# A change to a kernel

A Trainium2 kernel in raw Bass. Each change is traced through the code before it is run; then its result is given, and at the end why.

## The inputs

From the reference program:

~~~python
D_MODEL = 1024
BATCH = 1
SEQ = 512
DEPTH = 1
CONV_CH = D_MODEL
CONV_WIDTH = 31
N_HEADS = 16
HEAD_DIM = 64
ATTN_DIM = N_HEADS * HEAD_DIM
DILATION_GROUPS = ((128, 1), (512, 4), (2048, 16))
ATTN_BLOCK = 128
D_FF = 2816
FFN_CONV_WIDTH = 3
EPS = 1e-6
SPLITS = (2 * CONV_CH, 2 * CONV_CH + ATTN_DIM, 2 * CONV_CH + 2 * ATTN_DIM, 2 * CONV_CH + 3 * ATTN_DIM)
IN_COLS = 2 * CONV_CH + 3 * ATTN_DIM + 2 * D_MODEL
DEPTH_2 = 2
CHUNK = 64
Q_BLOCK = 128
N_MIXERS = 3
HEAD_DIM_2 = D_MODEL // N_HEADS
INNER = N_HEADS * HEAD_DIM_2
IDX_HEADS = 8
IDX_DIM = 64
TOPK_MAX = 256
DIFF_HEADS = N_HEADS // 2
DIFF_DIM = HEAD_DIM_2
ROPE_THETA = 10000.0
LN_EPS = 1e-5
RMS_EPS = 1e-5
ALPHA = (2.0 * DEPTH_2) ** 0.25
BETA = (8.0 * DEPTH_2) ** -0.25
A_IN = 4 * INNER + IDX_HEADS * IDX_DIM + IDX_HEADS + IDX_DIM
B_IN = 4 * INNER
C_IN = 4 * INNER
_drawn_inputs = setup_inputs
def setup_inputs(seed=0):
    out = dict(first_inputs(seed))
    for name, value in second_inputs(seed + 1).items():
        if name != "x":
            out[name + "_2"] = value
    return out
def setup_inputs(seed=0):
    import zlib
    import numpy as np
    out = dict(_drawn_inputs(seed))
    spreads = {}
    factors = {'gate_b': 8.0, 'conv_b': 3.847, 'q_norm_g': 3.914, 'k_norm_g': 3.407, 'ffn_conv_b': 3.867}
    for name, (base, spread) in spreads.items():
        noise = np.random.default_rng([zlib.crc32(name.encode()), seed]).standard_normal(out[name].shape)
        drawn = base * np.exp(spread * noise) if base else spread * noise
        out[name] = __import__('jax').numpy.asarray(drawn.astype(out[name].dtype))
    for name, factor in factors.items():
        out[name] = (out[name] * factor).astype(out[name].dtype)
    return out
~~~

## The kernel

This version passes the check below. Parts that the changes do not touch are left out, as marked.

~~~python
from contextlib import ExitStack
import math
import numpy as np
import concourse.bass as bass
from concourse import mybir
ALU = mybir.AluOpType
ACT = mybir.ActivationFunctionType
F32 = mybir.dt.float32
F32R = mybir.dt.float32r
I32 = mybir.dt.int32
P = 128
S = 512
D = 1024
KT = D // P
NT = S // P
# ... lines 16 to 97 left out
    slots, before = [], []
# ... lines 99 to 120 left out
        for sem, value, at in tokens:
# ... lines 122 to 125 left out
    def run(self, fn, after=(), cost=0.1):
# ... lines 127 to 131 left out
    def silent(self, fn, after=(), cost=0.0):
# ... lines 133 to 149 left out
class Block:
    def __init__(self, nc, ctx, io):
# ... lines 152 to 156 left out
        def at(name, kib, shape, dt=F32):
            return nc.alloc_sbuf_tensor_at(name, [P] + shape, dt, offset=base + int(kib * K))
# ... lines 159 to 163 left out
            self.w_lo.append(at(f"w_lo{3 + i}", a + 4, [CHUNK], F32R))
        self.x_hi = at("x_hi", 44, [KT, S], F32R)
        self.x_lo = at("x_lo", 60, [KT, S], F32R)
        self.r0 = at("r0", 76, [KT, S])
        self.r0v = at("r0v", 76, [PAIRS, NT, P])
        self.r1 = at("r1", 92, [KT, S])
        self.r1v = at("r1v", 92, [PAIRS, NT, P])
        self.gates = at("gates", 108, [2 * KT, S])
        self.hid_hi = [at("hid0_hi", 108, [KT, S], F32R), self.x_hi]
        self.hid_lo = [at("hid0_lo", 124, [KT, S], F32R), self.x_lo]
        self.o_hi = at("o_hi", 108, [KT, S], F32R)
        self.o_lo = at("o_lo", 124, [KT, S], F32R)
        self.qi_both = [[at(f"qi_both{c}{a}", 108 + 4 * c + 2 * a, [S], F32R) for a in range(2)] for c in range(4)]
        self.ki_both = at("ki_both", 124, [S], F32R)
        self.ki_lo = at("ki_lo", 126, [S], F32R)
        self.score = at("score", 128, [1152])
        self.turned = [at(f"turned{s}", 136 + 2 * s, [S]) for s in range(2)]
        self.idle = [at(f"idle{s}", a, [S]) for s, a in enumerate((156, 158, 160, 162, 164, 133))]
        self.pad_lo = at("pad_lo", 156, [4, S + PAD])
        self.pad_hi = at("pad_hi", 140 - 8.5, [4, S + PAD])
        self.a_hi = at("a_hi", 140, [KT, S], F32R)
        self.a_lo = at("a_lo", 156, [KT, S], F32R)
        self.q_both = [[at(f"q_both{s}{a}", 140 + 8 * s + 2 * a, [S], F32R) for a in range(2)] for s in range(2)]
        self.k_both = [[at(f"k_both{s}{a}", 144 + 8 * s + 2 * a, [S], F32R) for a in range(2)] for s in range(2)]
        self.k_lo = [at(f"k_lo{s}", 36 + 2 * s, [S], F32R) for s in range(2)]
        self.pt_hi = at("pt_hi", 156, [1280], F32R)
# ... lines 190 to 197 stand in the diff
        self.soft = at("soft", 180, [1280])
        self.ident_r = at("ident_r", 185, [P], F32R)
        self.never_r = at("never_r", 185.5, [P], F32R)
        self.never = at("never", 186, [P])
        self.half = [at(f"half{s}", 184 + 2 * s, [S]) for s in range(2)]
        self.cos = at("cos", 184, [S])
        self.sin = at("sin", 186, [S])
        self.alibi = [at(f"alibi{s}", 188 + 2 * s, [S]) for s in range(2)]
        self.stick = at("stick", 188, [1280])
        self.select = at("select", 188, [1280])
        self.tmp = [at(f"tmp{s}", 192 + 2 * s, [S]) for s in range(2)]
        self.shift = [at(f"shift{k}", 188 + k, [HALF]) for k in range(KT)]
        self.vec = at("vec", 196, [NVEC])
        self.ident = at("ident", 198, [P])
        self.tri = at("tri", 198.5, [P], F32R)
        self.full = at("full", 199, [P], F32R)
        self.small = at("small", 199.5, [384])
        self.ext = [at(f"ext{s}", 201 + 2 * s, [S]) for s in range(3)]
        assert 207 * K <= 212832
        self.n_small = 0
        self.rope_set = [(self.raw[j], self.turned[j], self.ext[1 + j]) for j in range(2)] + [self.idle[0:3], self.idle[3:6]]
        psum = [Bank(ctx.enter_context(nc.psum_tensor(f"bank{i}", [P, S], F32))) for i in range(8)]
        self.psum = psum
        self.ring = psum[0:7]
        self.sbank = psum[3:5]
        self.tbank = psum[5:7]
# ... lines 224 to 245 left out
        self.now = 0.0
# ... lines 247 to 250 left out
    def load(self, slot, out, in_, after=()):
# ... lines 252 to 258 left out
    def mm(self, out, lhsT, rhs, start, stop, after=(), signal=False, resumed=False):
        def fn(e):
            return e.matmul(out, lhsT, rhs, start=start, stop=stop, skip_group_check=resumed)
        cost = max(out.shape[-1], P) / 2400 * (1 if lhsT.dtype == F32R else 4)
        return self.pe.run(fn, after, cost) if signal else self.pe.silent(fn, after, cost)
    def turn(self, out, in_, ident, after=(), signal=False):
        def fn(e):
            return e.transpose(out, in_, ident)
        return self.pe.run(fn, after, 0.107) if signal else self.pe.silent(fn, after, 0.107)
    def a_op(self, out, in_, func, after=(), **kw):
        return self.act.run(lambda e: e.activation(out, in_, func, **kw), after, 0.07 + size(out) * 0.00086 + 0.09 * len(kw))
    def v_copy(self, out, in_, after=()):
        return self.dve.run(lambda e: e.tensor_copy(out, in_), after, 0.07 + size(out) * 0.0008)
    def v_tt(self, out, a, b, op, after=()):
# ... lines 273 to 278 left out
    def v_stt(self, out, a, s, b, op0, op1, after=()):
        return self.dve.run(lambda e: e.scalar_tensor_tensor(out, a, s, b, op0, op1), after, 0.07 + size(out) * 0.00115)
    def v_fill(self, out, value, after=()):
        return self.dve.run(lambda e: e.memset(out, value), after, 0.07 + size(out) * 0.0006)
    def p_tt(self, out, a, b, op, after=()):
        return self.pool.run(lambda e: e.tensor_tensor(out, a, b, op), after, 0.06 + size(out) * 0.00225)
    def p_ts(self, out, a, s1, s2, op0, op1, after=()):
        return self.pool.run(lambda e: e.tensor_scalar(out, a, s1, s2, op0, op1), after, 0.06 + size(out) * 0.0012)
    def tt(self, out, a, b, op, after=()):
        ready = through(after)
        by_dve = max(self.dve.time, ready) + size(out) * 0.00106
        by_pool = max(self.pool.time, ready) + size(out) * 0.00225
        return (self.v_tt if by_dve < by_pool else self.p_tt)(out, a, b, op, after)
# ... lines 292 to 311 left out
    def bank_soon(self):
        while all(b.open or b.pending or through(b.free) > self.pe.time for b in self.ring):
# ... lines 314 to 320 left out
    def start(self, steps, time=None):
        self.resume(self.pe.time if time is None else time, steps)
    def resume(self, time, steps):
        self.now = time
# ... lines 325 to 343 left out
    def know(self, table, key):
        while key not in table:
            yield 0.3
        return table[key]
# ... lines 348 to 368 left out
    def loads(self):
        while self.n_dma < len(self.plan):
            c = self.n_dma
            if c >= 3:
                yield [(yield from self.know(self.chunk_hi, c - 3))] + (yield from self.know(self.chunk_lo, c - 3))
# ... lines 374 to 379 left out
        after = [self.chunk_hi[c - 3]] + self.chunk_lo[c - 3] if c >= 3 else []
        self.chunk_in[c] = self.load(f"w{s}", self.w_raw[s][:, 0:w], self.io["weights"][c, :, 0:w], after)
        self.n_dma += 1
    def splits(self):
        while self.n_split < len(self.plan):
            c = self.n_split
            after = [(yield from self.know(self.chunk_in, c))]
            if self.slots[c] >= 3:
                scores, weights = yield from self.know(self.phase_done, more_slots(self.plan[c])[0])
                after += yield from self.know(scores if self.slots[c] in AFTER_SCORES else weights, HEADS - 1)
            if self.slot_before[c] is not None:
                after.append((yield from self.know(self.chunk_done, self.slot_before[c])))
            yield after
            self.n_split += 1
            self.start(self.split(c, after), self.now)
        self.n_streams -= 1
    def split(self, c, after):
        s = self.slots[c]
        w = chunk_width(self.plan[c])
        raw, hi, lo = self.w_raw[c % 3][:, 0:w], self.w_hi[s][:, 0:w], self.w_lo[s][:, 0:w]
        self.chunk_hi[c] = self.a_op(hi, raw, ACT.Copy, after)
        yield [self.chunk_hi[c]]
        for n in range(2):
            part = slice(w // 2 * n, w // 2 * (n + 1))
            behind = self.pool.time > self.now + 1.0 and self.dve.time < self.now + 0.3
            tok = (self.v_tt if behind else self.p_tt)(lo[:, part], raw[:, part], hi[:, part].bitcast(F32), ALU.subtract,
# ... lines 406 to 420 left out
    def unit(self, c, b, k, hi, lo, ready, last, signal=False):
# ... lines 422 to 424 left out
        self.mm(b.ap[:, :], wh[:, sl], hi(k), k == 0, False, ready(k) + [w_hi])
        self.mm(b.ap[:, :], wh[:, sl], lo(k), False, False)
        return self.mm(b.ap[:, :], wl[:, sl], hi(k), False, last, w_lo, signal=last or signal)
    def tiles(self, keys, hi, lo, ready, evict, n_k=KT):
        for key in keys:
# ... lines 430 to 434 left out
            for k in range(n_k):
                last = k == n_k - 1
                tok = self.unit(c, b, k, hi, lo, ready, last)
                if last:
# ... lines 439 to 441 left out
    def two_tiles(self, keys, hi, lo, ready, evict, n_k=KT, known=None, late=(), may=None, used=None):
# ... lines 443 to 449 left out
        for k in range(n_k - 1):
            while known is not None and k not in known and self.in_heads:
                yield "idle"
            for c, b in zip(cs, bs):
                tok = self.unit(c, b, k, hi, lo, ready, False, used is not None and c == cs[-1])
# ... lines 455 to 458 left out
        for key in late:
# ... lines 460 to 465 left out
            for k in range(n_k - 1):
                self.unit(cs[-1], bs[-1], k, hi, lo, ready, False)
# ... lines 468 to 471 left out
        for key, c, b in zip(list(keys) + list(late), cs, bs):
            tok = self.unit(c, b, n_k - 1, hi, lo, ready, True)
# ... lines 474 to 478 left out
    def half_tiles(self, keys, hi, lo, ready, evict):
        cs = [self.take(key) for key in keys]
        for half in range(2):
            cols = slice(HALF * half, HALF * (half + 1))
            for key, c in zip(keys, cs):
# ... lines 484 to 487 left out
                for k in range(KT):
                    sl = slice(k * P, (k + 1) * P)
                    self.mm(out, wh[:, sl], hi(k)[:, cols], k == 0, False, ready(k) + [self.got(self.chunk_hi, c)])
                    self.mm(out, wh[:, sl], lo(k)[:, cols], False, False)
                    last = k == KT - 1
                    tok = self.mm(out, wl[:, sl], hi(k)[:, cols], False, last, self.got(self.chunk_lo, c), signal=last)
                    if last:
# ... lines 495 to 507 left out
        return self.a_op(out, src, ACT.Identity, after, scale=scale[:, t:t + 1])
    def values(self, name, ready, v_all, out_ready, scale, own=()):
        for half in range(2):
            moved, banks = [], []
            for c4 in range(4):
                c = self.take((name, 4 * half + c4))
                for j in range(2):
                    k = 2 * c4 + j
                    for t in range(NT):
# ... lines 517 to 522 left out
                        end = j == 1 and t == NT - 1
# ... lines 524 to 526 left out
                        if k == KT - 1:
# ... lines 528 to 533 left out
                            if t == NT - 1:
# ... lines 535 to 538 left out
    def value_unit(self, c, j, k, t, b, ready, signal):
        wh, wl = self.w_hi[self.slots[c]], self.w_lo[self.slots[c]]
        cols = slice(j * S, (j + 1) * S)
        toks = slice(t * P, (t + 1) * P)
        last = k == KT - 1
        x_hi, x_lo = self.x_hi[:, k, toks], self.x_lo[:, k, toks]
        self.mm(b.ap[:, :], x_hi, wh[:, cols], k == 0, False, ready + [self.got(self.chunk_hi, c)])
        self.mm(b.ap[:, :], x_lo, wh[:, cols], False, False)
        return self.mm(b.ap[:, :], x_hi, wl[:, cols], False, last, self.got(self.chunk_lo, c), signal=last or signal)
    def half_values(self, name, x_ready, v_all):
# ... lines 549 to 551 left out
        for n, order in enumerate(orders):
            banks = {}
            for k, half, t in order:
# ... lines 555 to 561 left out
                end = k % 2 == 1 and t == NT - 1
# ... lines 563 to 565 left out
                if k == KT - 1:
# ... lines 567 to 573 left out
                    if t == NT - 1:
# ... lines 575 to 577 left out
    def column_sums(self, b, col, acc, start, last, after, tiles=range(NT)):
        for t in tiles:
            ends = t == tiles[-1]
            tok = self.mm(b.ap[:, col + t:col + t + 1], acc[:, t * P:(t + 1) * P], self.ones, start and t == tiles[0],
                          last and ends, after if t == tiles[0] else (), signal=last and ends)
        return tok
    def rsqrt(self, m, y, t, ready):
        tok = self.v_ts(y.bitcast(I32), m.bitcast(I32), -0.5, MAGIC, ALU.mult, ALU.add, [ready])
        for _ in range(3):
            tok = self.v_tt(t, y, y, ALU.mult, [tok])
            tok = self.v_stt(t, t, -0.5, m, ALU.mult, ALU.mult, [tok])
            tok = self.v_stt(y, t, 1.5, y, ALU.add, ALU.mult, [tok])
        return tok
    def spread(self, b, y, after, tiles=range(NT)):
        for t in tiles:
            ends = t == tiles[-1]
            tok = self.mm(b.ap[:, t * P:(t + 1) * P], y[:, t:t + 1].to_broadcast([P, P]), self.ident[:, :], t == tiles[0],
                          ends, after, signal=ends)
        return tok
    def rms(self, acc, ready, eps, y):
        yield ready
        b = yield from self.bank_soon()
        tok = self.column_sums(b, 0, acc, True, True, ready)
        yield [tok]
        m, t = self.stat_m, self.stat_t
        tok = self.v_ts(m, b.ap[:, 0:NT], 1.0 / D, eps, ALU.mult, ALU.add, [tok])
        b.release([tok])
        tok = self.rsqrt(m, y, t, tok)
# ... lines 606 to 608 left out
    def parts(self, hi, lo, src, ready, after=(), scale=None):
        ready = list(ready) + list(after)
        yield ready
        if scale is None:
            t_hi = self.a_op(hi, src, ACT.Copy, ready)
            yield [t_hi]
            t_lo = self.tt(lo, src, hi.bitcast(F32), ALU.subtract, ready + [t_hi])
        else:
            t_hi = self.a_op(hi, src, ACT.Identity, ready, scale=scale)
            yield [t_hi]
            t_lo = self.v_stt(lo, src, scale, hi.bitcast(F32), ALU.mult, ALU.subtract, ready + [t_hi])
        return [t_hi, t_lo]
    def stacked(self, tiles, src, ready, scale=1.0, low=None, slot=0):
# ... lines 622 to 627 left out
        toks = list(his)
        for a in range(2):
            yield [his[a]]
            hi = tiles[a][own[a], :]
            if low is not None:
                toks.append(self.load(f"both{slot}{a}", tiles[a][own[1 - a], :].bitcast(F32), hi.bitcast(F32), ready + [his[a]]))
            lo = tiles[a][own[1 - a], :] if low is None else low[own[a], :]
            toks.append(self.v_stt(lo, src[own[a], :], by[a], hi.bitcast(F32), ALU.mult, ALU.subtract, ready + [his[a]]))
        return toks
# ... lines 637 to 642 left out
    def constants(self):
# ... lines 644 to 650 left out
        self.row_min = [self.cols(NT) for _ in range(2)]
        self.row_sum = [self.cols(NT) for _ in range(2)]
        self.row_inv = [self.cols(NT) for _ in range(2)]
        self.top8 = [self.cols(8) for _ in range(NT)]
        self.wi = self.cols(NT * IDX_HEADS)
# ... lines 656 to 665 left out
    def load_x(self, j, after=()):
        return self.load(f"x{j}", self.r1[:, 2 * j:2 * j + 2, :], self.io["x"][:, 2 * j:2 * j + 2, :], after)
    def first_norm(self):
# ... lines 669 to 694 left out
        def tile(k):
            x, g = self.r1[:, k, :], self.v("norm1_g", k)
            hi, lo = self.x_hi[:, k, :], self.x_lo[:, k, :]
            ready = [x_in[k], g_in]
            t_hi = self.a_op(hi, x, ACT.Identity, ready, scale=g)
            t_lo = self.v_stt(lo, x, g, hi.bitcast(F32), ALU.mult, ALU.subtract, ready + [t_hi])
            self.h_ready[k] = [t_hi, t_lo]
        def weights(c, half):
            cols = slice(half * S, (half + 1) * S)
            raw, hi, lo = self.w_raw[c][:, cols], self.w_hi[c][:, cols], self.w_lo[c][:, cols]
            ready = [early[(c, half)]]
            t_hi = self.a_op(hi, raw, ACT.Copy, ready)
            t_lo = self.v_tt(lo, raw, hi.bitcast(F32), ALU.subtract, ready + [t_hi])
# ... lines 708 to 724 left out
        def squares():
            sums[0] = self.a_op(acc[:, :], self.r1[:, 0, :], ACT.Square, [x_in[0]])
            for k in range(1, KT):
                sq = self.tmp[k % 2][:, :]
                after = [x_in[k], (yield from self.know(sums, max(k - 2, 0)))]
                yield after
                t = self.a_op(sq, self.r1[:, k, :], ACT.Square, after)
                self.start(add(k, sq, t), self.now)
# ... lines 733 to 736 left out
        def add(k, sq, t):
            yield [t]
            before = yield from self.know(sums, k - 1)
            sums[k] = self.tt(acc[:, :], acc[:, :], sq, ALU.add, [before, t])
# ... lines 741 to 743 left out
        def norm():
            tok = yield from self.know(sums, KT - 1)
# ... lines 746 to 760 left out
    def glu_evict(self, key, b, tok):
# ... lines 762 to 766 left out
        wide = yield from self.know(self.wide_ready, "h")
        th = self.tmp[c % 2][:, :]
        free = (yield from self.know(self.glu_done, c - 2)) if c >= 2 else wide
# ... lines 770 to 775 left out
        t = self.v_stt(th, th, 1.0, vb.ap[:, :], ALU.add, ALU.mult, [t, vtok])
# ... lines 777 to 779 left out
    def conv(self):
# ... lines 781 to 783 left out
        for c in range(KT):
# ... lines 785 to 788 left out
            last = [None, None]
            for w in range(TAPS):
# ... lines 791 to 793 left out
                if w == 0:
                    last[0] = self.v_ts(out, src, tap, self.v("conv_b", c), ALU.mult, ALU.add,
                                        self.glu_done[c] + [self.conv_w_ready] + self.pads_ready)
                elif w == 1:
                    last[1] = self.v_ts(out, src, tap, None, ALU.mult, after=odd_free)
                else:
                    last[w % 2] = self.v_stt(out, src, tap, out, ALU.mult, ALU.add, [last[w % 2]])
                yield
            done = self.v_tt(even, even, odd[:, :], ALU.add, last)
# ... lines 803 to 806 left out
    def conv_square(self, c, even, acc, done):
# ... lines 808 to 815 left out
        self.conv_sq = self.p_tt(acc, acc, sq, ALU.add, [t, self.conv_sq])
# ... lines 817 to 823 left out
    def gate_evict(self, key, b, tok):
# ... lines 825 to 829 left out
        after = [tok] + (yield from self.know(self.wide_ready, "h"))
# ... lines 831 to 838 left out
    def head_columns(self, kind, pp):
# ... lines 840 to 842 left out
        for half in range(2):
            c = self.take((kind, pp, half))
            wh, wl = self.w_hi[self.slots[c]], self.w_lo[self.slots[c]]
            for n in range(2):
# ... lines 847 to 850 left out
                for i in range(4):
                    k = 4 * half + i
                    cols = slice(2 * P * i, 2 * P * (i + 1))
                    for j in range(2):
                        last = k == KT - 1
                        signal = last and j == 1 or n == 1 and i == 3 and j == 1
                        toks = slice((2 * n + j) * P, (2 * n + j + 1) * P)
                        out = b.ap[:, 2 * P * j:2 * P * (j + 1)]
                        x_hi, x_lo = self.x_hi[:, k, toks], self.x_lo[:, k, toks]
                        again = j == 1
                        self.mm(out, x_hi, wh[:, cols], k == 0 and j == 0, False, self.h_ready[k] + [self.got(self.chunk_hi, c)],
                                resumed=again)
                        self.mm(out, x_lo, wh[:, cols], False, False, resumed=again)
                        tok = self.mm(out, x_hi, wl[:, cols], False, last, self.got(self.chunk_lo, c), signal=signal,
                                      resumed=again)
# ... lines 866 to 873 left out
    def head_rows(self, kind, pp, n, b, tok):
# ... lines 875 to 880 left out
        t2 = self.a_op(sq, b.ap[:, :], ACT.Square, [tok] + free)
# ... lines 882 to 885 left out
        t3 = self.dve.run(lambda e: e.tensor_reduce(m[:, 8 * n:8 * n + 8], src, mybir.AxisListType.X, ALU.add), [t2] + self.norm_done,
                          0.07 + S * 0.00106)
        self.square_free[n] = [t3]
        if n == 0:
            self.first_rows = [t1, t3]
            return
        inv2 = self.h_inv2.rearrange("p (t o) -> p t o", o=1).to_broadcast([P, NT, 4])
        inv = self.h_inv.rearrange("p (t o) -> p t o", o=1).to_broadcast([P, NT, 4])
        m3, y3 = m.rearrange("p (t h) -> p t h", t=NT), y.rearrange("p (t h) -> p t h", t=NT)
        tok = self.v_stt(m3, m3, 1.0 / 64, inv2, ALU.mult, ALU.mult, self.first_rows + [t3] + self.wide_ready["h"])
        tok = self.v_ts(m, m, 1e-6, None, ALU.add, after=[tok])
        tok = self.rsqrt(m, y, w, tok)
        tok = self.v_tt(y3, y3, inv, ALU.mult, [tok])
        done = []
        for i in range(2):
            part = raw[:, S * i:S * (i + 1)].rearrange("p (h d) -> p h d", d=64)
            scale = y[:, 8 * i:8 * i + 8].rearrange("p (h o) -> p h o", o=1).to_broadcast([P, 8, 64])
            done.append(self.tt(part, part, scale, ALU.mult, [tok, t1] + self.first_rows))
        self.norm_done = done
        toks = []
        for a in range(2):
            toks += yield from self.turn_rows(2 * pp + a, j, a, done)
        self.turned_rows[j] = toks
    def turn_rows(self, p, j, a, ready):
        yield ready + (yield from self.slot_free(p))
        b = yield from self.bank_soon()
        for t in range(NT):
            tok = self.turn(b.ap[:, t * P:(t + 1) * P], self.tok_raw[j][:, t, a * P:(a + 1) * P], self.ident[:, :], ready,
                            signal=t == NT - 1)
        self.start(self.turned_pair(p, j, b, tok), self.now)
        return [tok]
    def turned_pair(self, p, j, b, tok):
        g = self.neg_q_g if j == 0 else self.v("k_norm_g")
        toks = yield from self.stacked_pair(p, j, b.ap, [tok, self.q_g_ready], g)
        b.release(toks)
        self.half_ready[(p, j)] = toks
        if (p, 1 - j) in self.half_ready:
            self.qk_ready[p] = self.half_ready[(p, 0)] + self.half_ready[(p, 1)]
    def slot_free(self, p):
        return (yield from self.know(self.s_done, 2 * p - 3)) if p >= 2 else []
    OFF = (0, 128, 384, 768)
    KOFF = (0, 512, 1024, 896)
    def score_tile(self, h, i, b, off, start, signal):
# ... lines 929 to 933 left out
        self.mm(out, q[:, rows], k[:, 0:n], start, False)
        return self.mm(out, q[r, rows], k_lo[r, 0:n], False, True, signal=signal)
    def soft_min(self, h, i, b, off, tok):
# ... lines 937 to 942 left out
        def fn(e):
            return e.tensor_tensor_reduce(pr, src, bias, 1.0, 3e38, ALU.add, ALU.min, low)
# ... lines 945 to 950 left out
    def scores_a(self, h):
# ... lines 952 to 956 left out
        t3 = self.soft_min(h, 3, b0, 0, k3)
        b0.release([t3])
# ... lines 959 to 962 left out
        t2 = self.soft_min(h, 2, b1, 0, k2)
# ... lines 964 to 966 left out
        def steps():
            for i, t in ((3, t3), (2, t2), (0, t0)):
# ... lines 969 to 971 left out
    def scores_b(self, h):
# ... lines 973 to 980 left out
        def steps():
            yield [t1]
            yield from self.know(self.exps[h], 0)
# ... lines 984 to 990 left out
            for i in (0, 3, 1, 2):
                pr = self.prob[s][:, self.OFF[i]:self.OFF[i] + P * (i + 1)]
                ready[i] = self.p_ts(pr, pr, self.row_inv[s][:, i:i + 1], 0.0, ALU.mult, ALU.add, [inv, self.exps[h][i]])
            self.p_ready[h] = ready
        self.start(steps())
    def turn_keys(self, h, j, b, off, signal):
        ready = self.got(self.p_ready, h)
        for i in range(j, NT):
            src = self.prob[h % 2][:, self.OFF[i] + j * P:self.OFF[i] + (j + 1) * P]
            n = off + (i - j) * P
            tok = self.turn(b.ap[:, n:n + P], src, self.ident[:, :], [ready[i]], signal=signal and i == NT - 1)
        return tok
    def turn_parts(self, h, b, a, n, tok, js):
        hi, lo = self.pt_hi[:, a:a + n], self.pt_lo[:, a:a + n]
        after = [tok] + self.pv_done.get(h - 1, [])
# ... lines 1006 to 1010 left out
        t2 = self.v_tt(lo, b.ap[:, 0:n], hi.bitcast(F32), ALU.subtract, after + [t])
# ... lines 1012 to 1032 left out
    def split_v(self, p, v_all):
        after = (yield from self.know(self.v_ready, p)) + self.pv_done.get(2 * p - 1, [])
        yield after
        his, toks = [], []
        for a in range(2):
            src = v_all[:, p, :, 64 * a:64 * a + 64]
            hi = self.v_hl[:, :, a, 64 * a:64 * a + 64]
            lo = self.v_hl[:, :, a, 64 * (1 - a):64 * (1 - a) + 64]
            his.append((hi, lo, src, self.a_op(hi, src, ACT.Copy, after)))
        for hi, lo, src, t in his:
            yield [t]
            toks += [t, self.tt(lo, src, hi.bitcast(F32), ALU.subtract, after + [t])]
        self.v_split[p] = toks
    def weigh(self, h, hi, lo, ready, b):
# ... lines 1047 to 1050 left out
        for j in order:
# ... lines 1052 to 1054 left out
            self.mm(out, self.v_hl[:, j, a, :], hi[:, o:o + n], j == 0, False, ready(j))
            last = j == order[-1]
            tok = self.mm(out, self.v_hl[:, j, a, :], lo[:, o:o + n], False, last, signal=last)
        self.pv_done[h] = [tok]
        b.pending = True
        def steps():
# ... lines 1061 to 1068 left out
            t2 = self.v_tt(out[own, :], b.ap[own, :], half[own, :], ALU.add, [t] + after)
# ... lines 1070 to 1116 left out
    def heads(self, v_all, *amounts):
        b0, b1 = self.sbank
        t0, t1 = self.tbank
        def weights(h):
            if all((h, j) in self.pt_ready for j in range(NT)) and h // 2 in self.v_split:
                return [t for j in range(NT) for t in self.pt_ready[(h, j)]] + self.v_split[h // 2]
# ... lines 1123 to 1143 left out
    def may_score(self, h):
        bias = [self.bias(h, i)[1] for i in range(NT)]
# ... lines 1146 to 1151 left out
    def first_mixers(self):
# ... lines 1153 to 1174 left out
        def pads():
            toks = []
            for c in range(4):
                toks += yield from self.pad_known(c)
            return toks
# ... lines 1180 to 1202 left out
    def first_o(self, p):
        h_used = yield from self.know(self.h_used, p)
        self.os_ready[p] = yield from self.parts(self.x_hi[:, p, :], self.x_lo[:, p, :], self.r1[:, p, :], self.o_ready[p],
                                                 h_used)
    def attn_evict(self, key, b, tok):
        g = KT + key[1]
        after = [tok, (yield from self.know(self.gate_ready, g))]
        yield after
        gt = self.gates[:, self.gate_slot[g], :]
        t = self.v_stt(gt, gt, 1.0, b.ap[:, :], ALU.add, ALU.mult, after)
        b.release([t])
        self.y_b[key[1]] = t
    def first_out(self):
        x_in = [self.load_x(j, self.got(self.os_ready, 2 * j) + self.got(self.os_ready, 2 * j + 1)) for j in range(4)]
        a_ready = {}
        def conv_norm():
# ... lines 1219 to 1222 left out
            for k in range(KT):
# ... lines 1224 to 1227 left out
                self.start(conv_silu(k, t), self.now)
                yield 1.45
        def conv_silu(k, t):
            r = self.r0[:, k, :]
            th = self.ext[k % 2][:, :]
            after = [t] + ((yield from self.know(th_free, k - 2)) if k >= 2 else [])
# ... lines 1234 to 1236 left out
            t = self.v_stt(r, th, 1.0, r, ALU.add, ALU.mult, [t, t2])
            th_free[k] = [t]
            a_ready[k] = yield from self.parts(self.a_hi[:, k, :], self.a_lo[:, k, :], r, [t], self.pv_done[HEADS - 1])
# ... lines 1240 to 1246 left out
        def conv_evict(key, b, tok):
            c = key[1]
            ga, gb = self.gates[:, self.gate_slot[c], :], self.gates[:, self.gate_slot[KT + c], :]
            t = self.v_stt(ga, ga, 1.0, b.ap[:, :], ALU.add, ALU.mult, [tok, self.gate_ready[c]])
            b.release([t])
            t = self.v_stt(gb, gb, 2.0, ga, ALU.mult, ALU.add, [t, (yield from self.know(self.y_b, c))])
            m_ready[c] = yield from self.parts(self.x_hi[:, c, :], self.x_lo[:, c, :], gb, [t], [o_used])
# ... lines 1254 to 1258 left out
        def out_evict(key, b, tok):
            c = key[1]
            x = self.r1[:, c, :]
            t = self.v_stt(x, b.ap[:, :], 0.25, x, ALU.mult, ALU.add, [tok, x_in[c // 2]])
# ... lines 1263 to 1265 left out
            self.start(square(c, x, t), self.now)
            self.h2_ready[c] = yield from self.parts(self.a_hi[:, c, :], self.a_lo[:, c, :], x, [t], a_used, self.v("norm2_g", c))
        def square(c, x, t):
# ... lines 1269 to 1271 left out
            else:
                before = yield from self.know(self.sq_tok, c - 1)
                t2 = self.a_op(sq, x, ACT.Square, [t, before])
                yield [t2]
                self.sq_tok[c] = self.v_tt(acc, acc, sq, ALU.add, [t2, before])
# ... lines 1277 to 1282 left out
    def feed_forward(self):
        wide = self.ext[0][:, :]
        def norm():
            tok = yield from self.know(self.sq_tok, KT - 1)
# ... lines 1287 to 1294 left out
        def up_evict(key, b, tok):
# ... lines 1296 to 1300 left out
            after = [tok] + (yield from self.know(self.wide_ready, "h2"))
            if i >= 2:
                after += yield from self.know(buf_free, i - 2)
# ... lines 1304 to 1309 left out
            t = self.v_stt(u[:, 2:S], z[:, 0:S - 2], self.v("ffn_w0", n), u[:, 2:S], ALU.mult, ALU.add, [t])
            t = self.v_stt(u[:, 1:S], z[:, 0:S - 1], self.v("ffn_w1", n), u[:, 1:S], ALU.mult, ALU.add, [t])
# ... lines 1312 to 1314 left out
            val = yield from self.know(z_used, i)
# ... lines 1316 to 1319 left out
            t2 = self.v_stt(th, th, 1.0, u, ALU.add, ALU.mult, [t2])
# ... lines 1321 to 1323 left out
            toks = yield from self.parts(self.hid_hi[g % 2][:, j, :], self.hid_lo[g % 2][:, j, :], prod, [t2],
                                         down_used.get(g - 2, []))
            hid_ready[(g, j)] = toks
            buf_free[i] = toks
        def down_evict(key, b, tok):
            g, c = key[1], key[2]
            x = self.r1[:, c, :]
            t = self.v_stt(x, b.ap[:, :], 0.5, x, ALU.mult, ALU.add, [tok, self.sum_ready[c]])
            b.release([t])
            self.sum_ready[c] = t
            if g == len(GROUPS) - 1:
                self.x_ready[c] = yield from self.parts(self.x_hi[:, c, :], self.x_lo[:, c, :], x, [t], down_used[1])
# ... lines 1336 to 1359 left out
    def rope(self, j, b, tok, scale, rows):
# ... lines 1361 to 1371 left out
        t2 = self.p_tt(sh[r, :], sh[r, :], self.sin[r, :], ALU.mult, [moved, self.sin_in])
        yield [t1, t2]
        return self.v_tt(out[r, :], out[r, :], sh[r, :], ALU.add, [t1, t2])
    def index_evict(self, key, b, tok):
        kind, c = key
        if kind == "qi":
            j = (1, 2, 3, 0)[c]
            if j == 0:
                yield from self.know(self.qi_ready, "ki")
            t = yield from self.rope(j, b, tok, 1.0, P)
            toks = yield from self.stacked(self.qi_both[c], self.rope_set[j][2], [t] + self.hid_used)
            self.rope_free[j] = toks
            self.qi_ready[c] = toks
# ... lines 1385 to 1387 left out
        self.start(self.index_weights(wcol, tw), self.now)
# ... lines 1389 to 1392 left out
        t2 = self.a_op(self.ki_both[64:128, :], src, ACT.Copy, [t] + self.hid_used)
        yield [t1]
        hi = self.ki_both[0:64, :].bitcast(F32)
        t3 = self.v_tt(self.ki_lo[0:64, :], src, hi, ALU.subtract, [t, t1] + self.hid_used)
        t4 = self.v_tt(self.ki_lo[64:128, :], src, hi, ALU.subtract, [t, t1])
        self.rope_free[0] = [t2, t4]
        self.qi_ready["ki"] = [t1, t2, t3, t4]
    def index_weights(self, wcol, tw):
        yield [tw]
        wb = yield from self.bank_soon()
        for q in range(NT):
            done = self.turn(wb.ap[:, 64 * q:64 * q + 64], wcol[64:128, q * P:(q + 1) * P], self.ident[64:128, 64:128], [tw],
                             signal=q == NT - 1)
        yield [done]
        for q in range(NT):
# ... lines 1408 to 1411 left out
    def index_scores(self):
        t0 = self.v_fill(self.score[:, :], 0.0, self.hid_used)
        for i in range(1, NT):
            a = self.SOFF[i] + P * i
            t0 = self.v_fill(self.score[0:64, a + 64:a + P], -BIG, [t0])
        tok = {i: t0 for i in range(1, NT)}
# ... lines 1418 to 1420 left out
        def add(n, i, hd, b, t):
            w = P * (i + 1)
            rel = self.rel[n % 4][:, 0:w]
            free = (yield from self.know(rel_free, n - 4)) if n >= 4 else []
# ... lines 1425 to 1429 left out
            tok[i] = self.v_stt(acc, rel, self.wi[:, c:c + 1], acc, ALU.mult, ALU.add, [t, tok[i], self.wi_ready])
# ... lines 1431 to 1434 left out
        def products():
            n = 0
            for hd in range(IDX_HEADS):
                r = slice(64 * (hd % 2), 64 * (hd % 2) + 64)
                q = self.qi_both[hd // 2][hd % 2]
                for i in (3, 2, 1):
# ... lines 1441 to 1445 left out
                    self.mm(out, q[:, rows], self.ki_both[:, 0:w], True, False, ready(hd))
                    t = self.mm(out, q[r, rows], self.ki_lo[r, 0:w], False, True, signal=True)
                    b.pending = True
                    self.start(add(n, i, hd, b, t))
# ... lines 1450 to 1454 left out
        tok = dict(self.score_done)
# ... lines 1456 to 1472 left out
    def silu_gate(self, p, b, tok):
        g = self.r1[:, p, :]
        after = [tok] + self.x_ready[p]
# ... lines 1476 to 1478 left out
        t = self.v_stt(g, g, 1.0, b.ap[:, :], ALU.add, ALU.mult, [t, tok])
        b.release([t])
        self.gate_ready[p] = t
    def gated(self, p):
        o = self.r0[:, p, :]
        after = self.o_ready[p] + [(yield from self.know(self.gate_ready, p))]
        yield after
        t = self.tt(o, o, self.r1[:, p, :], ALU.mult, after)
        after = [t for j in (0, 1) for t in self.rope_free.get(j, [])] if p >= 6 else []
        toks = yield from self.parts(self.o_hi[:, p, :], self.o_lo[:, p, :], o, [t], after)
        self.os_ready[p] = toks
    def sparse_mixer(self):
# ... lines 1491 to 1508 left out
        def evict(key, b, tok):
# ... lines 1510 to 1514 left out
            yield from (self.know(done, (p - 1, j)) if p else self.know(self.qi_ready, 0 if j else 3))
            t = yield from self.rope(j, b, tok, -0.125 if j == 0 else 1.0, P)
            toks = yield from self.stacked_pair(p, j, self.rope_set[j][2], [t])
            self.rope_free[j] = toks
            done[(p, j)] = toks
# ... lines 1520 to 1530 left out
        self.pt_free = lambda: self.know(self.rope_free, 3)
# ... lines 1532 to 1539 left out
    def mix_evict(self, key, b, t, halves=(0, 1)):
# ... lines 1541 to 1546 left out
        t = self.v_stt(u, self.x_hi[:, c, cols].bitcast(F32), 2.0 * ALPHA, b.ap[:, 0:n], ALU.mult, ALU.add,
                       [t] + self.v_split[PAIRS - 1])
        b.release([t])
        t = self.v_stt(u, self.x_lo[:, c, cols].bitcast(F32), 2.0 * ALPHA, u, ALU.mult, ALU.add, [t])
# ... lines 1551 to 1557 left out
        else:
            before = yield from self.know(u_sq, (c - 1, halves[0]))
            t2 = self.a_op(sq, u, ACT.Square, [t, before])
            t1 = self.tt(su, su, u, ALU.add, [t, u_sum[(c - 1, halves[0])]])
            yield [t2]
            t2 = self.v_tt(acc, acc, sq, ALU.add, [t2, before])
        for half in halves:
            u_sum[(c, half)], u_sq[(c, half)] = t1, t2
    def project_and_norm(self, name, *norm):
# ... lines 1567 to 1570 left out
        hi, lo = (lambda k: self.o_hi[:, k, :]), (lambda k: self.o_lo[:, k, :])
        os_ready = self.os_ready
        first = FIRST_HALVED[name]
        for _ in self.tiles([(name, c) for c in range(3, first)], hi, lo, lambda k: os_ready[k], self.mix_evict):
            pass
        self.half_tiles([(name, c) for c in range(first, KT)], hi, lo, lambda k: os_ready[k], self.mix_evict)
    def half_norm(self, half, u_ready, u_sum, u_sq, g, bias, finish, paces):
        end = (KT - 1, half)
        t_u = yield from self.know(u_sum, end)
        t_q = yield from self.know(u_sq, end)
# ... lines 1581 to 1586 left out
        t = self.column_sums(b, NT, self.ext[2], False, True, [t_q], tiles)
        yield [t]
        t1 = self.v_ts(mu, b.ap[:, 2 * half:2 * half + 2], 1.0 / D, None, ALU.mult, after=[t])
        t2 = self.v_ts(m, b.ap[:, NT + 2 * half:NT + 2 * half + 2], 1.0 / D, None, ALU.mult, after=[t])
# ... lines 1591 to 1593 left out
        t = self.v_ts(m, m, 0.0, 4e-5, ALU.max, ALU.add, [t])
# ... lines 1595 to 1601 left out
        for k in range(KT):
            tok = u_ready[(k, half)]
            yield [tr, tok]
            self.start(finish(k, half, self.v(g, k), self.v(bias, k), (rb, tr), (nb, tn), tok), self.now)
            yield paces[half]
    def next_x(self, k, half, g, bias, rates, shifts, tok):
        cols = slice(HALF * half, HALF * (half + 1))
        (rb, tr), (nb, tn) = rates, shifts
        u, hi, lo = self.r0[:, k, cols], self.x_hi[:, k, cols], self.x_lo[:, k, cols]
# ... lines 1611 to 1613 left out
        t = self.v_stt(u, nb.ap[:, cols], g, u, ALU.mult, ALU.add, [tn, t])
# ... lines 1615 to 1619 left out
        t2 = self.v_stt(lo, u, bias, hi.bitcast(F32), ALU.add, ALU.subtract, [t1])
        self.x_ready[(k, half)] = [t1, t2]
    def result(self, k, half, g, bias, rates, shifts, tok):
# ... lines 1623 to 1625 left out
        after = [tn] + ((yield from self.know(self.shift_used, k)) if half else [])
# ... lines 1627 to 1635 left out
        t = (self.v_tt if half and k % 3 == 1 else self.p_tt)(u, u, shift, ALU.add, [t, t1])
# ... lines 1637 to 1642 left out
    def z_tiles(self, h):
# ... lines 1644 to 1648 left out
        toks = {}
        for j in (1, 3, 2, 0):
            if j != 3:
                self.acquire(banks[(0, 1, 2)[j]])
            rows, cols = slice(j * P, (j + 1) * P), slice(j * P, S)
            again = j == 3
            self.mm(z[j], k[:, rows], q[:, cols], j != 3, False, resumed=again)
            self.mm(z[j], k_lo[r, rows], q[r, cols], False, j in (1, 3), resumed=again)
            if j == 3:
                out = banks[1].ap.rearrange("p (a c) -> p a c", a=NT)[:, ::3, :]
                never = self.never_r[:, :].rearrange("p (o c) -> p o c", o=1).to_broadcast([P, 2, P])
            elif j != 1:
                out, never = z[j][:, 0:P], self.never_r[:, :]
            if j != 1:
                toks[j] = self.mm(out, self.ident_r[:, :], never, False, True, signal=True, resumed=again)
        self.s_done[h] = [toks[0]]
        self.start(self.softplus(h, [(512, banks[1].ap[:, :], toks[3]), (1024, z[2], toks[2]), (0, banks[0].ap[:, :], toks[0])]))
    def softplus(self, h, zs):
        soft = self.soft
        free = (yield from self.know(self.sp_ready, h - 1)) if h else []
        self.soft_read = {}
        for n, (o, src, t) in enumerate(zs):
            yield [t] + free
            self.start(self.softplus_piece(h, n, o, src, t, free), self.now)
    def softplus_piece(self, h, n, o, src, t, free):
        so = self.soft[:, o:o + src.shape[1]]
        t1 = self.v_ts(so, src, 40.0, None, ALU.min, after=[t] + free)
        yield [t1]
        t2 = self.a_op(so, so, ACT.Exp, [t1])
        t2 = self.a_op(so, so, ACT.Ln, [t2], bias=1.0)
# ... lines 1679 to 1707 stand in the diff
            b.pending = True
        def steps():
            st = self.stick
            pieces = ((0, 512, banks[0].ap[:, :], done[0], banks[0], (0,)), (512, 512, banks[1].ap[:, :], done[3], banks[1], (1, 3)),
                      (1024, 256, z[2], done[2], banks[2], (2,)))
            ready = {}
            for o, w, src, tok, b, js in pieces:
                yield [tok] + self.pv_done.get(h - 1, [])
                self.start(piece(o, w, src, tok, b, js, ready), self.now)
            yield from self.know(ready, 2)
            yield from self.know(ready, 1)
            self.a_ready[h] = ready
        def piece(o, w, src, tok, b, js, ready):
            hi, lo, st = self.pt_hi[:, o:o + w], self.pt_lo[:, o:o + w], self.stick[:, o:o + w]
            after = [tok] + self.pv_done.get(h - 1, [])
            t1 = self.a_op(hi, src, ACT.Exp, after)
            t2 = self.a_op(st, src, ACT.Exp, after)
            b.release([t2])
            yield [t2]
            t3 = self.tt(lo, st, hi.bitcast(F32), ALU.subtract, [t2] + after)
            for j in js:
                ready[j] = [t1, t3]
        self.start(steps())
    def stick_gate(self, p, b, tok):
        g, s = self.r1[:, p, :], self.ext[1 + p % 2][:, :]
        after = [tok] + self.x_ready[(p, 1)] + ([(yield from self.know(self.gate_ready, p - 2))] if p >= 2 else [])
# ... lines 1734 to 1736 left out
        t2 = self.a_op(g, b.ap[:, :], ACT.Copy, after + [t1], scale=-1.0)
# ... lines 1738 to 1747 left out
    def stick_mixer(self):
        self.v_ready, self.gate_ready = {}, {}
        self.reset_heads("out_b")
        self.sp_ready, self.sp_part, self.sums_done, self.z_read, self.a_ready = {}, {}, {}, {}, {}
# ... lines 1752 to 1799 left out
        def sums():
            for h in range(HEADS):
                yield lambda: (self.sp_ready[h] + self.z_read[h] if h in self.sp_ready else None, [])
# ... lines 1803 to 1950 left out
~~~

## The check

Each version is built for the chip and then run in the instruction-level simulator with its race detector on. The run must end, and the outputs must be finite and agree with the reference within bounds. A version can fail by a data race, a semaphore race, a deadlock, NaN or inf, wrong values, a read of memory that it has not written, or a refusal by the build. The simulator fills memory that was never written with NaN and refuses most reads of bytes that still belong to an earlier tile.

## Change 1, to the kernel above

~~~diff
--- before.py
+++ after.py
@@ -190,8 +190,11 @@
         self.pt_lo = at("pt_lo", 161, [1280], F32R)
         self.prob = [at(f"prob{s}", 166 + 5 * s, [1280]) for s in range(2)]
         self.rel = [at(f"rel{s}", 166 + 2 * s, [S]) for s in range(4)]
-        self.sp_hi = at("sp_hi", 166, [1280], F32R)
-        self.sp_lo = at("sp_lo", 171, [1280], F32R)
+        sp_hi, sp_lo = at("sp_hi", 166, [9472], F32R), at("sp_lo", 171, [7168], F32R)
+        self.sp_hi, self.sp_lo = sp_hi[:, 0:1280], sp_lo[:, 0:1280]
+        self.both_hi, self.both_lo = sp_hi[:, 5248:5376], sp_lo[:, 4096:4224]
+        self.later = [a.rearrange("p (a c) -> p a c", a=2)[:, :, 0:P] for a in (sp_hi[:, 1024:9472], sp_lo[:, 1024:7168])]
+        self.both = at("both", 187.5, [P])
         self.v_hl = at("v_hl", 176, [NT, 2, P], F32R)
         self.raw = [at(f"raw{s}", 180 + 2 * s, [S]) for s in range(2)]
         self.tok_raw = [at(f"tok_raw{j}", a, [NT, 2 * P]) for j, a in enumerate((180, 40))]
@@ -1679,29 +1682,44 @@
         yield [t2]
         t3 = self.v_tt(so, src, so, ALU.max, [t2])
         self.z_read[h] = self.z_read.get(h, []) + [t3]
+        if n == 1:
+            self.start(self.softplus_both(h, [t3] + self.soft_tail), self.now)
+        self.soft_tail = [t3]
         after = [t3] + ((yield from self.know(self.sums_done, h - 1)) if h else [])
         hi, lo = self.sp_hi[:, o:o + src.shape[1]], self.sp_lo[:, o:o + src.shape[1]]
         yield after
         t = self.a_op(hi, so, ACT.Copy, after)
         yield [t]
         t2 = self.tt(lo, so, hi.bitcast(F32), ALU.subtract, after + [t])
-        self.sp_part[(h, n)] = [t, t2]
-        if all((h, m) in self.sp_part for m in range(3)):
-            self.sp_ready[h] = [t for m in range(3) for t in self.sp_part[(h, m)]]
+        self.sp_parts(h, n, [t, t2])
+    def sp_parts(self, h, n, toks):
+        self.sp_part[(h, n)] = toks
+        if all((h, m) in self.sp_part for m in range(4)):
+            self.sp_ready[h] = [t for m in range(4) for t in self.sp_part[(h, m)]]
+    def softplus_both(self, h, after):
+        yield after
+        t = self.tt(self.both[:, :], self.soft[:, 1152:1280], self.soft[:, 896:1024], ALU.add, after)
+        toks = yield from self.parts(self.both_hi[:, :], self.both_lo[:, :], self.both[:, :], [t],
+                                     [(yield from self.know(self.sums_done, h - 1))[0]] if h else [])
+        self.sp_parts(h, 3, toks + [t])
     def stick_sums(self, h):
         z = self.z_parts(h % 2)
         banks = self.z_banks[h % 2]
         self.pe.wait(self.got(self.sp_ready, h) + self.z_read[h] + [self.tri_ready, self.full_ready])
         done = {}
         for j in (0, 1, 3, 2):
-            for j2 in range(j, NT):
+            for j2 in range(j, NT if j >= 2 else NT - 1):
                 n = S - P * j2
                 o = self.KOFF[j2]
                 out = z[j][:, P * (j2 - j):S - P * j]
                 lhsT = self.tri[:, :] if j2 == j else self.full[:, :]
-                self.mm(out, lhsT, self.sp_hi[:, o:o + n], False, False, resumed=True)
+                hi, lo = self.sp_hi[:, o:o + n], self.sp_lo[:, o:o + n]
                 last = j2 == NT - 1
-                tok = self.mm(out, lhsT, self.sp_lo[:, o:o + n], False, last, signal=last, resumed=True)
+                if j < 2 and j2 == 2:
+                    hi, lo = self.later
+                    last = True
+                self.mm(out, lhsT, hi, False, False, resumed=True)
+                tok = self.mm(out, lhsT, lo, False, last, signal=last, resumed=True)
             done[j] = tok
         self.sums_done[h] = [done[2]]
         for b in banks:
~~~

### Trace

1. Hunks, in order.
- Hunk 1: `sp_hi` is declared as [9472] F32R at 166 KiB and `sp_lo` as [7168] F32R at 171 KiB. New views are `both_hi`, `both_lo` and `later`. A new F32 tile `both` [128] sits at 187.5 KiB. The wide declarations overlap prob, v_hl, soft, ident_r, never, stick, tmp, vec and ident.
- Hunk 2a: `softplus_piece` starts `softplus_both` at n == 1 and records `soft_tail`; `sp_ready` now needs 4 parts.
- Hunk 2b: `softplus_both` adds soft blocks 1152:1280 and 896:1024 into `both` and splits the sum into hi and lo.
- Hunk 2c: `stick_sums` for j < 2 drops the j2 = 3 trip and uses `later` as moving operand at j2 = 2. PSUM `z[j]`, signals on PE.

2. Addresses, with `offset=base + int(kib * K)` and 4-byte elements.
- `sp_hi` ends at 166 + 37 = 203 KiB, `sp_lo` at 171 + 28 = 199 KiB, both under the 207 KiB that `ext` already reaches. No new space beyond the old top.
- `both_hi` = element 5248 = 20992 B = 20.5 KiB, so 186.5 to 187 KiB.
- `both_lo` = element 4096 = 16 KiB, so 187 to 187.5 KiB. `both` covers 187.5 to 188 KiB.
- Neighbours: `soft` 180 to 185, `ident_r` 185, `never_r` 185.5, `never` 186 to 186.5, `stick` from 188. The three new regions fall in the gap 186.5 to 188 without overlap.
- `sin` (186 to 188) and `half[1]` (186 to 188) also cover the gap. Is either live in the stick phase? `ident_r` and `never_r` sit inside `half[0]` and `cos` (184 to 186), and `never` inside `half[1]`; `z_tiles` reads `ident_r` and `never_r` every head. The lines of `weigh` that choose `half` are left out, so its choice in this phase is not printed. The printed lines show no stick-phase access to `sin` or `half[1]`.

3. The `later` patterns. Hi: 9472 − 1024 = 8448, a = 2 gives c = 4224. Block 0 is 1024:1152, block 1 is 5248:5376, exactly `both_hi`. Lo: 7168 − 1024 = 6144, c = 3072; block 1 is 4096:4224, exactly `both_lo`. Steps 4224 and 3072 are below the 32768 at which the Trainium skill, "SBUF — State Buffer", says the 16-bit step field fails, and both stay inside the tensor's row, so partitions still come from dim 0. The moving operand is [P, 2, 128] F32R in SBUF, 256 columns; `out = z[j][:, P*(2-j):S-P*j]` is 256:512 for j = 0 and 128:384 for j = 1, 256 wide. `z_tiles` shows a 3-D F32R moving operand, `never`, but against a 3-D output; here the output is 2-D with equal element count. The build's shape rule is not printed; the counts match. The bytes actually touched are only 1024:1152 and the `both` parts, so the wide declaration reads nothing of v_hl or vec.

4. Values. `KOFF = (0, 512, 1024, 896)`: key tile 2 holds 1024:1280 for queries 256:512, so 1152:1280 is key tile 2 at queries 384:512. Key tile 3 holds 896:1024 for queries 384:512. Old code for j < 2: full·sp[tile 2] into queries 256:512, plus full·sp[tile 3] into 384:512. New code: full·[sp[1024:1152], sp2 + sp3]. By linearity the sum is identical up to one fp32 rounding. Loop trips: j = 0 runs j2 = 0 (tri), 1 (full), 2 (later, last); j = 1 runs j2 = 1 (tri), 2 (later, last); j = 3 runs j2 = 3; j = 2 runs j2 = 2 (tri), 3 (full, last). `tok` is set on a signalled matmul in each group. All matmuls keep `start=False`, adding onto z, whose bits `z_tiles` set. The arithmetic holds.

5. Is `soft_tail` the right token? Pieces: n = 0 at 512:1024 (banks[1], key tiles 1 and 3), n = 1 at 1024:1280, n = 2 at 0:512. `both` needs n = 1's t3 and n = 0's t3. `soft_tail` at n == 1 is whatever piece last passed its t3. `softplus` starts n = 0 before n = 1; in `z_tiles` toks[3] precedes toks[2] on PE, where matmuls complete in program order per the Trainium skill, "TensorE: Matmul & The Clock Gate". Both t1 run on DVE, n = 0 first; both t2 pairs go to ACT, resumed at t1 time, n = 0 first; so n = 0's t3 is traced before n = 1's. n = 2's t1 follows n = 1's on DVE, so it does not slip between. For h = 0, `soft_tail` exists by then. If n = 1 had overtaken n = 0, h = 0 would raise an attribute error; the time order above excludes that. The resume lines are left out, but every printed yield keeps this order.

6. Read of `soft` by the add, against the next head's overwrite. `softplus(h+1)` takes `free = sp_ready[h]`, and t1 waits `[t] + free`. `sp_ready[h]` now includes part 3 = `toks + [t]`, with `t` the add. The overwrite of 896:1024 and 1152:1280 therefore waits on the add.

7. Rewrite of `both` at head h against readers at h − 1 (ACT copy t_hi, subtract t_lo). The add waits t3(h), which follows t2, t1(h), and t1(h) waited `sp_ready[h-1]`, containing t_hi and t_lo of part 3. The chain is a sequence of semaphore waits on completion, so the write-after-read is closed by `after=[t] + free`.

8. Rewrite of `both_hi` and `both_lo` against PE reads of `later` at h − 1. `parts` receives `sums_done[h-1][0]` = done[2], the last matmul issued in order (0, 1, 3, 2), and both t_hi and t_lo wait `ready`, which includes it. In-order matmul completion covers the j = 0 and 1 reads. For h = 0 the earlier users of 186.5 to 188 are `sin` and `half[1]` from previous phases, finished well upstream of the x that feeds z; the add follows z through t3.

9. Read-after-write on PE. `self.pe.wait(self.got(self.sp_ready, h) + ...)` covers all four parts before any matmul. `both_hi` and `both_lo` are written through views of `sp_hi` and `sp_lo`, the same names `later` reads, so the ownership check finds its own writes. They are produced as F32R by ACT Copy and a subtract, as `parts` does elsewhere with F32R targets. The add reads SBUF only, partitions 0 to 127 on both inputs, legal on DVE or Pool.

10. Deadlock and removed signals. Part 3 depends on t3(h) and `sums_done[h-1]`, the same inputs as the other pieces; nothing waits on a later head. The removed j2 = 3 trip carried the signal for done[0] and done[1]; `last = True` moves it to j2 = 2. Nothing is lost.

11. Weighing. No fault is certain. Possible ones: a build refusal of the 3-D moving operand against a 2-D output, then a clash with `half[1]` in unprinted lines. The riskiest new access is the PE read of `later` block 1, closed by the `sp_ready` wait with four parts and, for the rewrite, by `sums_done[h-1]` in `parts`. The forecast is that this version passes.

Verdict before the run: it passes the check (chance of passing: 80 in 100).

### Result

The version passed the check.

## Why change 1 passed

A near version read memory that it had not written, or went out of bounds:

~~~text
RuntimeError: Attempt to read data for sbuf tensor later_hi_125 (id: 83) accessed memory that's potentially conflicting with
  - sp_hi_120 (line 158, 
~~~

From that version to this one:

~~~diff
--- before.py
+++ after.py
@@ -191,9 +191,9 @@
         self.prob = [at(f"prob{s}", 166 + 5 * s, [1280]) for s in range(2)]
         self.rel = [at(f"rel{s}", 166 + 2 * s, [S]) for s in range(4)]
-        self.sp_hi = at("sp_hi", 166, [1280], F32R)
-        self.sp_lo = at("sp_lo", 171, [1280], F32R)
+        sp_hi, sp_lo = at("sp_hi", 166, [9472], F32R), at("sp_lo", 171, [7168], F32R)
+        self.sp_hi, self.sp_lo = sp_hi[:, 0:1280], sp_lo[:, 0:1280]
+        self.both_hi, self.both_lo = sp_hi[:, 5248:5376], sp_lo[:, 4096:4224]
+        self.later = [a.rearrange("p (a c) -> p a c", a=2)[:, :, 0:P] for a in (sp_hi[:, 1024:9472], sp_lo[:, 1024:7168])]
         self.both = at("both", 187.5, [P])
-        self.both_hi, self.both_lo = at("both_hi", 186.5, [P], F32R), at("both_lo", 187, [P], F32R)
-        self.later = [at("later_hi", 170, [2, 4224], F32R)[:, :, 0:P], at("later_lo", 175, [2, 3072], F32R)[:, :, 0:P]]
         self.v_hl = at("v_hl", 176, [NT, 2, P], F32R)
         self.raw = [at(f"raw{s}", 180 + 2 * s, [S]) for s in range(2)]
~~~

The weakest place is the PE read of `later`. One operand of shape [P, 2, 128] covers two regions written by different instructions: elements 1024:1152 from piece n = 1, and the `both` parts at 186.5 and 187 KiB.

The near version put identical bytes under separate names: `later_hi` at 170 KiB is element 1024 of `sp_hi`, and its second block lands at 170 + 16.5 = 186.5 KiB. Nothing wrote under `later_hi`. The message names the pair: `later_hi_125` conflicting with `sp_hi_120`. The rest is cut off.

The rule comes from the check and the message: the simulator refuses most reads of bytes that still belong to another tensor. The fix is `sp_hi, sp_lo = at("sp_hi", 166, [9472], F32R), at("sp_lo", 171, [7168], F32R)`, with `both_hi`, `both_lo` and `later` sliced from them, so writer and reader share a name.

Aliases such as `r0` and `r0v` stand in the passing kernel too; likely each is written under its own name before its read. Order is held by `range(4)` in `sp_parts`, the `self.pe.wait(self.got(self.sp_ready, h)` line, and `sums_done[h-1]` in `parts`. The addresses match in both versions, so the refusal is likely the checker's alone; the chip is not run.

The trace in hindsight. The forecast was right. Step 9 decided it: `later` reads the same tensors that `both_hi`, `both_lo` and the pieces write, which is exactly what the near version lacked.

Step 2 (choice of `half` in `weigh`), step 5 (resume order for `soft_tail`) and the h = 0 part of step 8 rested on left-out lines. The result settles, in the simulator only, that the build accepts the 3-D moving operand against a 2-D output, that no race with `half[1]` or `sin` was detected, and that the add into `both` was ordered after the writes of both `soft` blocks it reads.

To carry over. When a strided operand joins two separately written regions in raw Bass, check that it is sliced from the same declared tensor the writers use, since the simulator refuses most reads through a fresh alias at the same address.
